# A change to a kernel

A Trainium2 kernel in Tile. Each change is traced through the code before it is run; then its result is given, and at the end why.

## The inputs

From the reference program:

~~~python
D_MODEL = 1024
BATCH = 1
SEQ = 1024
DEPTH = 1
CHUNK = 64
LEFT_CHUNKS = 8
BAND_CHUNKS = LEFT_CHUNKS + 1
BAND = BAND_CHUNKS * CHUNK
N_HEADS = 8
HEAD_DIM = 64
ATTN_WIDTH = N_HEADS * HEAD_DIM
MAX_REL = 128
N_REL = CHUNK + MAX_REL
ATTN_SCALE = 1.0 / math.sqrt(HEAD_DIM)
NEG_INF = -1e30
SSM_WIDTH = 512
SSM_GROUP = 16
SSM_GROUPS = SSM_WIDTH // SSM_GROUP
SSM_STATE = 64
DT_MIN = 0.001
DT_MAX = 0.1
NORM_EPS = 1e-6
IN_COLS = 4 * ATTN_WIDTH + 2 * SSM_WIDTH + 2 * D_MODEL
SPLITS = list(np.cumsum([ATTN_WIDTH, ATTN_WIDTH, ATTN_WIDTH, ATTN_WIDTH, SSM_WIDTH, SSM_WIDTH, D_MODEL])[:])
kernel_name = "hybrid_band_attn_s5_gated_block"
~~~

The reference program's inputs, by name, type and shape:

~~~text
x: float32 [1, 1024, 1024]
norm_gain: float32 [1, 1024]
w_in: float32 [1, 1024, 5120]
rel_bias: float32 [1, 8, 192]
ssm_a_re: float32 [1, 32, 64]
ssm_a_im: float32 [1, 32, 64]
ssm_log_dt: float32 [1, 32]
ssm_b_re: float32 [1, 32, 64, 16]
ssm_b_im: float32 [1, 32, 64, 16]
ssm_c_re: float32 [1, 32, 16, 64]
ssm_c_im: float32 [1, 32, 16, 64]
ssm_d: float32 [1, 512]
w_glu: float32 [1, 512, 1024]
b_glu: float32 [1, 1024]
w_attn_out: float32 [1, 512, 1024]
w_ssm_out: float32 [1, 512, 1024]
gate_bias: float32 [1, 2048]
w_out: float32 [1, 1024, 1024]
final_gain: float32 [1024]
~~~

## The kernel

This version passes the check below.

~~~python
import math
from contextlib import ExitStack
import concourse.bass as bass
import concourse.tile as tile
from concourse import mybir
from concourse._compat import with_exitstack
from concourse.masks import make_identity
F32 = mybir.dt.float32
F32R = mybir.dt.float32r
I32 = mybir.dt.int32
AF = mybir.ActivationFunctionType
ALU = mybir.AluOpType
PSUM = bass.MemoryType.PSUM
DRAM = bass.MemoryType.DRAM
P = 128
L = 1024
D = 1024
KT = D // P
HALF = 512
NH = 8
DH = 64
GC = 16
NS = 64
T8 = 8
NJ = L // T8
NP = 16
MAGIC = 12582912.0
RATE_SSM = 4.0
RATE_ATT = 1.0
ATT_ENG = [None, {mybir.EngineType.PE}, {mybir.EngineType.PE, mybir.EngineType.DVE}, {mybir.EngineType.PE, mybir.EngineType.DVE, mybir.EngineType.Activation}, {mybir.EngineType.PE, mybir.EngineType.Activation}]
FINE = 1
ATTM = 1
YP = 1
LAG = 2
STM = 1
SSMM = 0
SSM_STEPS = [10, 4, 4, 0, 2, 28, 22, 4]
XTB = 5
NU = 4
MV = 6
PLO = 1
PL = 1
PL0 = 1
NEWT = 1
NWARM = 20
HPV = 1
PATTERN = "STSTT"
VB = 8
NHOLD = 1
NPM = 3
NPB = 6
NGA = 5
WVP = 0
@with_exitstack
def trunk_kernel(ctx: ExitStack, tc: tile.TileContext, x, x_t, ng, w_m, w_v, bias, a_re, a_im, log_dt,
                 b_re, b_im, c_re, c_im, d_gc, w_glu, b_glu, w_ao, w_so, gate_b, w_out, fg, out):
    nc = tc.nc
    vec, act, pool, pe = nc.vector, nc.scalar, nc.gpsimd, nc.tensor
    const = ctx.enter_context(tc.tile_pool(name="const", bufs=1))
    h16 = ctx.enter_context(tc.tile_pool(name="h16", bufs=4))
    wp = ctx.enter_context(tc.tile_pool(name="wp", bufs=2))
    vp = ctx.enter_context(tc.tile_pool(name="vp", bufs=8))
    zp = ctx.enter_context(tc.tile_pool(name="zp", bufs=4))
    dr = ctx.enter_context(tc.tile_pool(name="dr", bufs=1, space=DRAM))
    ps_m = ctx.enter_context(tc.tile_pool(name="ps_m", bufs=NPM, space=PSUM))
    ps_2 = ctx.enter_context(tc.tile_pool(name="ps_2", bufs=5 - NPM, space=PSUM))
    ps_t = ctx.enter_context(tc.tile_pool(name="ps_t", bufs=2, space=PSUM))
    ps_v = ctx.enter_context(tc.tile_pool(name="ps_v", bufs=1, space=PSUM))
    def pm():
        return ps_m.tile([P, HALF], F32, tag="mm", name="mm")
    def pt():
        return ps_t.tile([P, HALF], F32, tag="pt", name="pt")
    ident = const.tile([P, P], F32, name="ident")
    make_identity(nc, ident)
    ones = const.tile([P, P], F32, name="ones")
    vec.memset(ones, 1.0)
    ng_c = const.tile([P, KT], F32, name="ng_c")
    wps = pt()
    for n in range(NWARM):
        pe.transpose(wps[:, :P], ident, ident)
    warm = const.tile([P, 1], F32, name="warm")
    vec.memset(warm, 0.0)
    act.activation(out=warm, in_=warm, func=AF.Sqrt)
    def tt(o, a, b, op, eng=None):
        (eng or vec).tensor_tensor(out=o, in0=a, in1=b, op=op)
    def ts(o, a, s1, op0, s2=None, op1=None, eng=None):
        if op1 is None:
            (eng or vec).tensor_scalar(out=o, in0=a, scalar1=s1, scalar2=None, op0=op0)
        else:
            (eng or vec).tensor_scalar(out=o, in0=a, scalar1=s1, scalar2=s2, op0=op0, op1=op1)
    def stt(o, a, s, b, op0, op1):
        vec.scalar_tensor_tensor(out=o, in0=a, scalar=s, in1=b, op0=op0, op1=op1)
    MUL, ADD, SUB = ALU.mult, ALU.add, ALU.subtract
    def split_hi(hi, src):
        act.activation(out=hi, in_=src, func=AF.Copy)
    def split_lo(lo, src, hi, eng=None):
        (eng or vec).tensor_tensor(out=lo, in0=src, in1=hi.bitcast(F32), op=SUB)
    def mm3(ps, lh, ll, rh, rl, first, last):
        pe.matmul(ps, lh, rh, start=first, stop=False)
        pe.matmul(ps, lh, rl, start=False, stop=False)
        pe.matmul(ps, ll, rh, start=False, stop=last)
    def rsqrt_mean(pool_, ss, n, eps, out=None):
        w = ss.shape[1]
        v = pool_.tile([P, 4], F32, tag="rs_v", name="rs_v")[:, :w]
        r = pool_.tile([P, 4], F32, tag="rs_r", name="rs_r")[:, :w]
        u = pool_.tile([P, 4], F32, tag="rs_u", name="rs_u")[:, :w]
        ts(v, ss, 1.0 / n, MUL, eps, ADD)
        vec.reciprocal(out=u, in_=v)
        act.activation(out=r, in_=u, func=AF.Sqrt)
        for _ in range(NEWT):
            if w == 1:
                stt(u, r, v, r, MUL, MUL)
            else:
                tt(u, r, r, MUL)
                tt(u, u, v, MUL)
            ts(u, u, -0.5, MUL, 1.5, ADD)
            o, r = r, r if out is None else out
            tt(r, o, u, MUL)
        return r
    def w_dma(src):
        def go():
            raw = wp.tile([P, D], F32, tag="w_raw", name="w_raw", bufs=1)
            nc.sync.dma_start(out=raw, in_=src)
            return raw
        return go
    def w_split(raw):
        hi = wp.tile([P, D], F32R, tag="w_hi", name="w_hi")
        lo = wp.tile([P, D], F32R, tag="w_lo", name="w_lo")
        split_hi(hi, raw)
        split_lo(lo, raw, hi)
        return hi.rearrange("p (k m) -> p k m", m=P), lo.rearrange("p (k m) -> p k m", m=P)
    class Stream:
        def __init__(self):
            self.w = None
            self.raw = None
        def start(self, task):
            self.w = task[1](task[0]())
        def run(self, tasks, after=None):
            for n, (_, _, run, ny) in enumerate(tasks):
                nxt = tasks[n + 1] if n + 1 < len(tasks) else after
                w, raw = self.w, None
                if nxt is not None:
                    with tc.high_priority():
                        raw = nxt[0]()
                for i, _ in enumerate(run(w)):
                    if i == max(ny // 2 - 1, 0) and nxt is not None:
                        with tc.high_priority():
                            self.w = nxt[1](raw)
                    yield
    stream = Stream()
    hT = []
    def proj(w, half):
        wh, wl = w
        ps = pm()
        sl = slice(half * HALF, (half + 1) * HALF)
        for k in range(KT):
            q, r = divmod(k, 4)
            mm3(ps, wh[:, k, :], wl[:, k, :], hT[0][q][:, r, sl], hT[1][q][:, r, sl], k == 0, k == KT - 1)
            if k % FINE == FINE - 1 and k < KT - 1:
                yield None
        yield ps
    def proj_task(src, evac):
        def run(w):
            for half in range(2):
                for ps in proj(w, half):
                    if ps is not None:
                        evac(half, ps)
                    yield
        return (w_dma(src), w_split, run, 2 * KT // FINE)
    def drive(main, back, rate):
        acc = 0.0
        for _ in main:
            acc += rate() if callable(rate) else rate
            while acc >= 1.0:
                next(back, None)
                acc -= 1.0
    sp = {}
    def ssm_params(tp, cpool):
        n2 = [P, NP]
        def ct(name, shape=n2):
            return cpool.tile(list(shape), F32, name=name)
        cnt = [0]
        blk = []
        def tmp(shape=n2, dt=F32):
            n = 1
            for z in shape[1:]:
                n *= z
            if not blk or cnt[0] + n > D:
                blk.append(tp.tile([P, D], F32, tag=("uu", "m", "el", "hs")[len(blk)], name="prm"))
                cnt[0] = 0
            v = blk[-1][:, cnt[0]:cnt[0] + n]
            cnt[0] += n
            if len(shape) == 3:
                v = v.rearrange("p (a b) -> p a b", a=shape[1])
            return v if dt == F32 else v.bitcast(dt)
        def exp_(o, xin):
            xc, k, r, p_, k1 = tmp(), tmp(), tmp(), tmp(), tmp()
            e1, e2 = tmp(n2, I32), tmp(n2, I32)
            ts(xc, xin, 173.0, ALU.min, -173.0, ALU.max)
            ts(k, xc, 1.4426950408889634, MUL, MAGIC, ADD)
            ts(k, k, -MAGIC, ADD)
            stt(r, k, -0.693359375, xc, MUL, ADD)
            stt(r, k, 2.12194440e-4, r, MUL, ADD)
            ts(p_, r, 1.0 / 5040.0, MUL)
            for c in (1.0 / 720, 1.0 / 120, 1.0 / 24, 1.0 / 6, 0.5, 1.0):
                stt(p_, p_, c, r, ADD, MUL)
            ts(k1, k, 0.5, MUL, MAGIC, ADD)
            ts(k1, k1, -MAGIC, ADD)
            tt(k, k, k1, SUB)
            ts(k1, k1, 127.0, ADD)
            ts(e1, k1, 8388608.0, MUL)
            ts(k, k, 127.0, ADD)
            ts(e2, k, 8388608.0, MUL)
            stt(o, p_, 1.0, e1.bitcast(F32), ADD, MUL)
            tt(o, o, e2.bitcast(F32), MUL)
        def cmul(orr, oi, ar, ai, br, bi, shape):
            t1, t2 = tmp(shape), tmp(shape)
            tt(t1, ar, br, MUL)
            tt(t2, ai, bi, MUL)
            tt(orr, t1, t2, SUB)
            t3, t4 = tmp(shape), tmp(shape)
            tt(t3, ar, bi, MUL)
            tt(t4, ai, br, MUL)
            tt(oi, t3, t4, ADD)
        lre, lim, ldt = tmp(), tmp(), tmp()
        bre, bim = tmp([P, NP, GC]), tmp([P, NP, GC])
        cre, cim = ct("c_re", [P, NP, GC]), ct("c_im", [P, NP, GC])
        for o, s in ((lre, a_re), (lim, a_im), (ldt, log_dt), (bre, b_re), (bim, b_im), (cre, c_re), (cim, c_im)):
            nc.scalar.dma_start(out=o, in_=s)
        dt, xr, mag, th = tmp(), tmp(), tmp(), tmp()
        exp_(dt, ldt)
        tt(xr, lre, dt, MUL)
        exp_(mag, xr)
        tt(th, lim, dt, MUL)
        k, r, r2, s, c = tmp(), tmp(), tmp(), tmp(), tmp()
        ts(k, th, 0.6366197723675814, MUL, MAGIC, ADD)
        ts(k, k, -MAGIC, ADD)
        stt(r, k, -1.5703125, th, MUL, ADD)
        stt(r, k, -4.8375129699707031e-4, r, MUL, ADD)
        stt(r, k, -7.5495243072509766e-8, r, MUL, ADD)
        stt(r, k, -2.5631600e-12, r, MUL, ADD)
        tt(r2, r, r, MUL)
        ts(s, r2, 2.7557319e-6, MUL)
        for cc in (-1.9841270e-4, 8.3333333e-3, -1.6666667e-1):
            stt(s, s, cc, r2, ADD, MUL)
        stt(s, s, 1.0, r, ADD, MUL)
        ts(c, r2, -2.7557319e-7, MUL)
        for cc in (2.4801587e-5, -1.3888889e-3, 4.1666667e-2, -0.5):
            stt(c, c, cc, r2, ADD, MUL)
        ts(c, c, 1.0, ADD)
        q, b2, sw, nsw, sg = tmp(), tmp(), tmp(), tmp(), tmp()
        ts(q, k, 0.25, MUL, -0.375, ADD)
        ts(q, q, MAGIC, ADD)
        ts(q, q, -MAGIC, ADD)
        stt(q, q, -4.0, k, MUL, ADD)
        ts(b2, q, 2.0, ALU.is_ge)
        stt(sw, b2, -2.0, q, MUL, ADD)
        ts(nsw, sw, -1.0, MUL, 1.0, ADD)
        cs, sn, t1, t2 = tmp(), tmp(), tmp(), tmp()
        tt(t1, s, nsw, MUL)
        tt(t2, c, sw, MUL)
        tt(sn, t1, t2, ADD)
        t3, t4 = tmp(), tmp()
        tt(t3, c, nsw, MUL)
        tt(t4, s, sw, MUL)
        tt(cs, t3, t4, ADD)
        ts(sg, b2, -2.0, MUL, 1.0, ADD)
        tt(sn, sn, sg, MUL)
        tt(sg, sw, b2, SUB)
        tt(sg, sg, sg, MUL)
        ts(sg, sg, -2.0, MUL, 1.0, ADD)
        tt(cs, cs, sg, MUL)
        pwr, pwi = ct("pwr", [P, 9, NP]), ct("pwi", [P, 9, NP])
        vec.memset(pwr[:, 0, :], 1.0)
        vec.memset(pwi[:, 0, :], 0.0)
        tt(pwr[:, 1, :], mag, cs, MUL)
        tt(pwi[:, 1, :], mag, sn, MUL)
        for n in (1, 2, 4):
            sh = [P, n, NP]
            cmul(pwr[:, n + 1:2 * n + 1, :], pwi[:, n + 1:2 * n + 1, :], pwr[:, 1:n + 1, :], pwi[:, 1:n + 1, :],
                 pwr[:, n:n + 1, :].broadcast_to(sh), pwi[:, n:n + 1, :].broadcast_to(sh), sh)
        nr, den, fr, fi = tmp(), tmp(), tmp(), tmp()
        ts(nr, pwr[:, 1, :], -1.0, ADD)
        ni = pwi[:, 1, :]
        tt(t1, lre, lre, MUL)
        tt(t2, lim, lim, MUL)
        tt(den, t1, t2, ADD)
        vec.reciprocal(out=den, in_=den)
        tt(t1, nr, lre, MUL)
        tt(t2, ni, lim, MUL)
        tt(fr, t1, t2, ADD)
        tt(fr, fr, den, MUL)
        tt(t3, ni, lre, MUL)
        tt(t4, nr, lim, MUL)
        tt(fi, t3, t4, SUB)
        tt(fi, fi, den, MUL)
        bbr, bbi = ct("bbr", [P, NP, GC]), ct("bbi", [P, NP, GC])
        sh = [P, NP, GC]
        cmul(bbr, bbi, fr.unsqueeze(2).broadcast_to(sh), fi.unsqueeze(2).broadcast_to(sh), bre, bim, sh)
        m8 = ct("m8")
        tt(m8, mag, mag, MUL)
        tt(m8, m8, m8, MUL)
        tt(m8, m8, m8, MUL)
        mur, mui = ct("mur", [P, 7, NP]), ct("mui", [P, 7, NP])
        def sqr(orr, oi, ar, ai):
            u1, u2, u3 = tmp(), tmp(), tmp()
            tt(u1, ar, ar, MUL)
            tt(u2, ai, ai, MUL)
            stt(u3, ar, 2.0, ai, MUL, MUL)
            g = tmp()
            tt(g, u1, u2, ADD)
            ts(g, g, -1.0, MUL, 2.0, ADD)
            tt(u1, u1, u2, SUB)
            tt(orr, u1, g, MUL)
            tt(oi, u3, g, MUL)
        x1, y1, x2, y2 = tmp(), tmp(), tmp(), tmp()
        sqr(x1, y1, cs, sn)
        sqr(x2, y2, x1, y1)
        sqr(mur[:, 0, :], mui[:, 0, :], x2, y2)
        for n in range(1, 7):
            sqr(mur[:, n, :], mui[:, n, :], mur[:, n - 1, :], mui[:, n - 1, :])
        dsb = ct("dsb", [GC, 2 * NP])
        nc.scalar.dma_start(out=dsb, in_=d_gc)
        ddg = ct("ddg", [GC, 2 * NP, GC])
        sh = [GC, 2 * NP, GC]
        tt(ddg, ident[:GC, :GC].unsqueeze(1).broadcast_to(sh), dsb.unsqueeze(2).broadcast_to(sh), MUL)
        sp.update(cre=cre, cim=cim, pwr=pwr, pwi=pwi, bbr=bbr, bbi=bbi, m8=m8, mur=mur, mui=mui, ddg=ddg)
    u_dr = [dr.tile([T8, P, NJ], F32, name=f"u_dr{b}") for b in range(4)]
    y_dr = [dr.tile([T8, P, NJ], F32, name=f"y_dr{b}") for b in range(4)]
    k_dr = [dr.tile([GC, 8, 2 * T8 - 1, GC], F32, name=f"k_dr{b}") for b in range(4)]
    def steps(n):
        for _ in range(SSM_STEPS[n]):
            yield
    def ssm_batch(b, sb, u_ready):
        pr = slice(4 * b, 4 * b + 4)
        v4 = "p a (t c) -> p a t c"
        def tmp(shape, i):
            z = sb.tile([P, 4 * 9 * GC], F32, tag=f"tmp{i}", name=f"tmp{i}")
            n = 1
            for s in shape[1:]:
                n *= s
            v = z[:, :n]
            if len(shape) == 4:
                return v.rearrange("p (a b c) -> p a b c", a=shape[1], b=shape[2])
            return v.rearrange("p (a b) -> p a b", a=shape[1])
        def cmul(orr, oi, ar, ai, br, bi, shape, conj=False):
            t1, t2 = tmp(shape, 0), tmp(shape, 1)
            tt(t1, ar, br, MUL)
            tt(t2, ai, bi, MUL)
            tt(orr, t1, t2, ADD if conj else SUB)
            t3, t4 = tmp(shape, 0), tmp(shape, 1)
            tt(t3, ai, br, MUL)
            tt(t4, ar, bi, MUL)
            tt(oi, t3, t4, SUB if conj else ADD)
        sh = [P, 4, T8, GC]
        er = sb.tile([P, 4, T8 * GC], F32, tag="er", name="er")
        ei = sb.tile([P, 4, T8 * GC], F32, tag="ei", name="ei")
        lam = [sp[n][:, 0:T8, pr].rearrange("p t g -> p g t").unsqueeze(3).broadcast_to(sh) for n in ("pwr", "pwi")]
        bb = [sp[n][:, pr, :].unsqueeze(2).broadcast_to(sh) for n in ("bbr", "bbi")]
        cmul(er.rearrange(v4, c=GC), ei.rearrange(v4, c=GC), lam[0], lam[1], bb[0], bb[1], sh)
        sh = [P, 4, 9, GC]
        qr = sb.tile([P, 4, 9 * GC], F32, tag="rr", name="qr")
        qi = sb.tile([P, 4, 9 * GC], F32, tag="ri", name="qi")
        lam = [sp[n][:, :, pr].rearrange("p t g -> p g t").unsqueeze(3).broadcast_to(sh) for n in ("pwr", "pwi")]
        cc = [sp[n][:, pr, :].unsqueeze(2).broadcast_to(sh) for n in ("cre", "cim")]
        cmul(qr.rearrange(v4, c=GC), qi.rearrange(v4, c=GC), lam[0], lam[1], cc[0], cc[1], sh)
        yield from steps(0)
        el = sb.tile([P, 4, 2, 2, NS], F32, tag="el", name="el")
        for hp in range(2):
            tp = pt().rearrange("p (a g r s) -> p a g r s", a=2, g=2, r=2)
            for a in range(2):
                for ri_, e in enumerate((er, ei)):
                    pe.transpose(tp[:, a, :, ri_, :], e[:, 2 * hp + a, :], ident)
            act.copy(out=el[:, 2 * hp:2 * hp + 2], in_=tp)
        qs = sb.tile([P, 4, 2, 9 * GC], F32, tag="qs", name="qs")
        bs = sb.tile([P, 4, 2, GC], F32, tag="bs", name="bs")
        for g in range(2):
            src = slice(64 * g, 64 * g + 64)
            act.copy(out=qs[0:64, :, g, :], in_=qr[src])
            act.mul(out=qs[64:128, :, g, :], in_=qi[src], mul=-1.0)
            act.copy(out=bs[0:64, :, g, :], in_=sp["bbr"][src, pr, :])
            act.copy(out=bs[64:128, :, g, :], in_=sp["bbi"][src, pr, :])
        yield from steps(2)
        kt = sb.tile([GC, 8, T8, GC], F32, tag="hs", name="kt")
        for hp in range(2):
            kp = pt()
            for i in range(4):
                a, g = 2 * hp + i // 2, i % 2
                pe.matmul(kp[:GC, i * P:(i + 1) * P], bs[:, a, g, :], qs[:, a, g, 0:P], start=True, stop=True)
            act.copy(out=kt[:, 4 * hp:4 * hp + 4].rearrange("c g t k -> c (g t k)"), in_=kp[:GC])
        tt(kt[:, :, 0, :], kt[:, :, 0, :], sp["ddg"][:, 8 * b:8 * b + 8, :], ADD)
        m = sb.tile([P, 8, T8, GC], F32, tag="m", name="m")
        nc.gpsimd.dma_start(out=k_dr[b][:, :, T8 - 1:, :], in_=kt)
        for r in range(T8):
            nc.gpsimd.dma_start(out=m[r * GC:(r + 1) * GC], in_=k_dr[b][:, :, r:r + T8, :])
        yield from steps(7)
        while not u_ready():
            yield
        uu = sb.tile([P, 8, NJ], F32, tag="uu", name="uu")
        nc.sync.dma_start(out=uu, in_=u_dr[b].rearrange("s (c g) j -> (s c) g j", g=8))
        tr = sb.tile([P, 4, NJ], F32, tag="tr", name="tr")
        ti = sb.tile([P, 4, NJ], F32, tag="ti", name="ti")
        vec.memset(tr[:, :, 0:1], 1.0)
        vec.memset(ti[:, :, 0:1], 0.0)
        for lv in range(7):
            n = 1 << lv
            sh = [P, 4, n]
            cmul(tr[:, :, n:2 * n], ti[:, :, n:2 * n], tr[:, :, 0:n], ti[:, :, 0:n],
                 sp["mur"][:, lv, pr].unsqueeze(2).broadcast_to(sh), sp["mui"][:, lv, pr].unsqueeze(2).broadcast_to(sh), sh)
        yield from steps(1)
        pe2 = [ps_2.tile([P, 4, NJ], F32, tag="s", name="b2") for _ in range(2)]
        for g in range(2):
            for a in range(4):
                pe.matmul(pe2[g][:, a, :], el[:, a, g].rearrange("p r s -> p (r s)"), uu[:, 2 * a + g, :],
                          start=True, stop=True)
        er = sb.tile([P, 4, NJ], F32, tag="er", name="sr")
        ei = sb.tile([P, 4, NJ], F32, tag="ei", name="si")
        for g in range(2):
            d = slice(64 * g, 64 * g + 64)
            act.copy(out=er[d], in_=pe2[g][0:64])
            act.copy(out=ei[d], in_=pe2[g][64:128])
        rr = sb.tile([P, 4, NJ], F32, tag="rr", name="rr")
        ri = sb.tile([P, 4, NJ], F32, tag="ri", name="ri")
        vec.memset(rr[:, :, 0:1], 0.0)
        vec.memset(ri[:, :, 0:1], 0.0)
        n = NJ - 1
        cmul(rr[:, :, 1:], ri[:, :, 1:], er[:, :, :n], ei[:, :, :n], tr[:, :, 1:], ti[:, :, 1:], [P, 4, n], conj=True)
        fr = sb.tile([P, 4, NJ], F32, tag="er", name="fr")
        fi = sb.tile([P, 4, NJ], F32, tag="ei", name="fi")
        for a in range(4):
            m8 = sp["m8"][:, 4 * b + a:4 * b + a + 1].broadcast_to([P, NJ])
            for o, i_ in ((fr, rr), (fi, ri)):
                vec.tensor_tensor_scan(out=o[:, a, :], data0=m8, data1=i_[:, a, :], initial=0.0, op0=MUL, op1=ADD)
        cmul(rr, ri, fr, fi, tr, ti, [P, 4, NJ])
        yield from steps(6)
        hs = sb.tile([P, 4, 2, NJ], F32, tag="hs", name="hs")
        for g in range(2):
            src = slice(64 * g, 64 * g + 64)
            act.copy(out=hs[0:64, :, g, :], in_=rr[src])
            act.copy(out=hs[64:128, :, g, :], in_=ri[src])
        yield from steps(3)
        yt = sb.tile([P, 8, NJ], F32, tag="yt", name="yt")
        for hp in range(2):
            py = pt()
            for i in range(4):
                a, g = 2 * hp + i // 2, i % 2
                o = py[:, i * P:(i + 1) * P]
                pe.matmul(o, m[:, 2 * a + g].rearrange("p t c -> p (t c)"), uu[:, 2 * a + g, :], start=True, stop=False)
                pe.matmul(o, qs[:, a, g, GC:], hs[:, a, g, :], start=False, stop=True)
            act.activation(out=yt[:, 4 * hp:4 * hp + 4, :].rearrange("p g j -> p (g j)"), in_=py, func=AF.Gelu_apprx_tanh)
        nc.sync.dma_start(out=y_dr[b].rearrange("t (c g) j -> (t c) g j", g=8), in_=yt)
        yield from steps(4)
    V, za = [], [None] * 4
    sb_cm = tc.tile_pool(name="ssm", bufs=1, side="right")
    sb = sb_cm.__enter__()
    xp_cm = tc.tile_pool(name="xp", bufs=1, side="right")
    xp = xp_cm.__enter__()
    xt = {}
    def load_x(i):
        a = vp.tile([P, D], F32, tag="v", name="x")
        nc.sync.dma_start(out=a, in_=x[i * P:(i + 1) * P, :])
        xt[i] = a
    xts = {}
    def load_xt(i, whole=True):
        xts[i] = vp.tile([P, KT, P], F32, tag="v", name="xt") if i == 5 else xp.tile([P, KT, P], F32, tag="xt", name="xt", bufs=XTB)
        if whole:
            nc.sync.dma_start(out=xts[i], in_=x_t[i])
    def load_xt_half(i, q):
        nc.sync.dma_start(out=xts[i][:, 4 * q:4 * q + 4, :], in_=x_t[i][:, 4 * q:4 * q + 4, :])
    wv, wv_h, wv_l = [], [], []
    def load_wv(i):
        raw = vp.tile([P, 2, HALF], F32, tag="v", name="wv_raw")
        nc.sync.dma_start(out=raw, in_=w_v[:, 2 * i:2 * i + 2, :])
        wv.append(raw)
    def new_wv(i):
        p_, t = (wp, ("w_hi", "w_lo")) if i < 2 else (zp, ("z", "z"))
        wv_h.append(p_.tile([P, 2, HALF], F32R, tag=t[0], name="wv_hi"))
        wv_l.append(p_.tile([P, 2, HALF], F32R, tag=t[1], name="wv_lo"))
    def hi_wv(i, j=slice(0, 2)):
        split_hi(wv_h[i][:, j, :], wv[i][:, j, :])
    def lo_wv(i, j=slice(0, 2), eng=None):
        split_lo(wv_l[i][:, j, :], wv[i][:, j, :], wv_h[i][:, j, :], eng)
    for j in range(2):
        hT.append([h16.tile([P, 4, L], F32R, tag="h16", name=f"hT{j}{q}") for q in range(2)])
    last_norm, last_sq = [None], [None]
    groups = {}
    def squares(tiles):
        g = groups[tiles] = xp.tile([P, 4], F32, tag="ss", name="ss", bufs=2)
        for j, i in enumerate(tiles):
            a = xt.pop(i)
            last_sq[0] = act.activation(out=a, in_=a, func=AF.Square, accum_out=g[:, j:j + 1])
    def root(tiles):
        n = len(tiles)
        inv = xp.tile([P, 4], F32, tag="inv" + str(tiles[0]), name="inv")[:, :n]
        rsqrt_mean(xp, groups[tiles][:, :n], D, 1e-6, inv)
        dg = xp.tile([P, 3, P], F32, tag="dg", name="dg")
        for j, i in enumerate(tiles):
            invs[i] = inv[:, j:j + 1]
            ts(dg[:, j, :], ident, inv[:, j:j + 1], MUL)
        groups[tiles] = dg
    bcs = {}
    def bcast(tiles):
        n = len(tiles)
        bc = pt()
        pe.matmul(bc[:, :n * P], ones, groups[tiles][:, :n, :].rearrange("p a b -> p (a b)"), start=True, stop=True)
        for j, i in enumerate(tiles):
            bcs[i] = bc[:, j * P:(j + 1) * P]
    def gain(i, q, eng=None):
        xg = xts[i][:, 4 * q:4 * q + 4, :]
        tt(xg, xg, ng_c[:, 4 * q:4 * q + 4].unsqueeze(2).broadcast_to([P, 4, P]), MUL, eng or pool)
    def half_x(i, q):
        return xts[i][:, 4 * q:4 * q + 4, :]
    def scale(i, q, bc):
        xg = half_x(i, q)
        last_norm[0] = vec.tensor_tensor(out=xg, in0=xg, in1=bc.unsqueeze(1).broadcast_to([P, 4, P]), op=MUL)
    def hi_h(i, q):
        split_hi(hT[0][q][:, :, i * P:(i + 1) * P], half_x(i, q))
    def lo_h(i, q, eng=None):
        sl = slice(i * P, (i + 1) * P)
        split_lo(hT[1][q][:, :, sl], half_x(i, q), hT[0][q][:, :, sl], eng)
    invs = [None] * KT
    def gains(i):
        gain(i, 0)
        gain(i, 1)
    def norm(i, eng=None):
        scale(i, 0, bcs[i])
        scale(i, 1, bcs[i])
        hi_h(i, 0)
        hi_h(i, 1)
        lo_h(i, 0, eng)
        lo_h(i, 1, eng)
    def v_prod(ps, i, k):
        sl = slice(i * P, (i + 1) * P)
        q, r = divmod(k, 4)
        mm3(ps, hT[0][q][:, r, sl], hT[1][q][:, r, sl], wv_h[k // 2][:, k % 2, :], wv_l[k // 2][:, k % 2, :],
            k == 0, k == KT - 1)
    def v_evac(ps, i):
        vt = vp.tile([P, NH, 2, DH], F32R, tag="v", name="vt")
        pv = ps.rearrange("p (h d) -> p h d", h=NH)
        if i < NU:
            act.activation(out=vt[:, :, 0, :], in_=pv, func=AF.Copy, scale=invs[i])
            stt(vt[:, :, 1, :], pv, invs[i], vt[:, :, 0, :].bitcast(F32), MUL, SUB)
        else:
            split_hi(vt[:, :, 0, :], pv)
            split_lo(vt[:, :, 1, :], pv, vt[:, :, 0, :])
        V.append(vt)
    def v_tile(i):
        ps = pm()
        for k in range(KT):
            v_prod(ps, i, k)
            yield
        v_evac(ps, i)
        yield
    def z_task(dst, i, src):
        def evac(half, ps):
            if half == 0:
                dst[i] = zp.tile([P, L], F32, tag="z", name="z")
            act.activation(out=dst[i][:, half * HALF:(half + 1) * HALF], in_=ps, func=AF.Silu)
        return proj_task(src, evac)
    u_done = [False] * 4
    def u_task(b):
        box = {}
        def evac(half, ps):
            if half == 0:
                box["us"] = sb.tile([P, T8, NJ], F32, tag="yt", name="us")
            us = box["us"]
            act.copy(out=us[:, :, half * 64:half * 64 + 64],
                     in_=ps.rearrange("c (j s) -> c s j", s=T8)[:, ::-1, :])
            if half == 1:
                nc.sync.dma_start(out=u_dr[b].rearrange("s p j -> p s j"), in_=us)
                u_done[b] = True
        return proj_task(w_m[b], evac)
    def ssm_all():
        yield from steps(5)
        zero = sb.tile([GC, 8, T8 - 1, GC], F32, tag="hs", name="zero")
        pool.memset(zero, 0.0)
        with tc.issue_after(last_sq[0].ins):
            for b in range(4):
                nc.scalar.dma_start(out=k_dr[b][:, :, 0:T8 - 1, :], in_=zero)
        for b in range(4):
            yield from ssm_batch(b, sb, lambda: u_done[b])
    qk_pools = [None, None]
    pairs = {}
    qk_done = set()
    def qk_tasks(p):
        hs = pairs[p] = [{}, {}]
        def evac_q(half, ps):
            if half == 0:
                bp = qk_pools[p % 2]
                ql = bp.tile([P, L], F32R, tag="blk", name="ql")
                for e in range(2):
                    hs[e]["ql"] = ql
                    hs[e]["qq"] = bp.tile([P, L], F32R, tag="blk", name="qq")
                    hs[e]["k2"] = bp.tile([P, L], F32R, tag="blk", name="k2")
            sl = slice(half * HALF, (half + 1) * HALF)
            for e in range(2):
                own, oth = slice(64 * e, 64 * e + 64), slice(64 - 64 * e, 128 - 64 * e)
                qq, ql = hs[e]["qq"], hs[e]["ql"]
                act.activation(out=qq[own, sl], in_=ps[own], func=AF.Copy, scale=0.125)
                act.activation(out=qq[oth, sl], in_=ps[own], func=AF.Copy, scale=0.125)
                stt(ql[own, sl], ps[own], 0.125, qq[own, sl].bitcast(F32), MUL, SUB)
        def evac_k(half, ps):
            sl = slice(half * HALF, (half + 1) * HALF)
            for e in range(2):
                own, oth = slice(64 * e, 64 * e + 64), slice(64 - 64 * e, 128 - 64 * e)
                k2 = hs[e]["k2"]
                act.activation(out=k2[own, sl], in_=ps[own], func=AF.Copy)
                tt(k2[oth, sl], ps[own], k2[own, sl].bitcast(F32), SUB)
            if half == 1:
                qk_done.add(p)
        return [proj_task(w_m[8 + 2 * p], evac_q), proj_task(w_m[9 + 2 * p], evac_k)]
    nc.scalar.dma_start(out=ng_c, in_=ng)
    u_tasks = [u_task(b) for b in range(4)]
    back = None
    ET = mybir.EngineType
    load_xt(0, False)
    load_xt(1, False)
    load_xt_half(0, 0)
    load_wv(0)
    load_xt_half(1, 0)
    load_wv(1)
    load_xt_half(0, 1)
    load_xt_half(1, 1)
    load_wv(2)
    load_wv(3)
    load_xt(2)
    load_x(0)
    load_x(1)
    load_xt(3)
    load_x(4)
    load_xt(4)
    load_x(2)
    load_x(3)
    load_x(5)
    load_xt(5)
    load_x(6)
    for i in range(4):
        new_wv(i)
    with tc.manual_schedule(engines={ET.PE, ET.DVE, ET.Activation, ET.Pool}) if STM else ExitStack():
        def head(i, q, eng=None):
            if eng != 0:
                gain(i, q, eng)
            hi_h(i, q)
            lo_h(i, q)
        gain(0, 0, vec)
        hi_h(0, 0)
        lo_h(0, 0)
        hi_wv(0, slice(0, 1))
        lo_wv(0, slice(0, 1))
        hi_wv(0, slice(1, 2))
        lo_wv(0, slice(1, 2))
        head(1, 0)
        pss = [pm(), pm()]
        for k in (0, 1):
            v_prod(pss[0], 0, k)
        for k in (0, 1):
            v_prod(pss[1], 1, k)
        hi_wv(1)
        lo_wv(1)
        for i in range(2):
            for k in (2, 3):
                v_prod(pss[i], i, k)
        head(0, 1)
        head(1, 1)
        for j in (2, 3):
            hi_wv(j)
            lo_wv(j)
            for i in range(2):
                for k in (2 * j, 2 * j + 1):
                    v_prod(pss[i], i, k)
    vps = pss + [None] * 6
    slow = pool if PLO else None
    todo = {
        (2, 0): lambda: (head(2, 0), head(2, 1)),
        (2, 1): lambda: (squares((0, 1)), root((0, 1)), gains(3), v_evac(vps[0], 0), v_evac(vps[1], 1), load_x(7), load_xt(6), load_xt(7)),
        (2, 6): lambda: (head(3, 0, 0), head(3, 1, 0)),
        (3, 0): lambda: (bcast((0, 1)), gains(4), squares((4,)), root((4,))),
        (3, 3): lambda: (bcast((4,)), norm(4), squares((2, 3, 5)), norm(0, slow), root((2, 3, 5))),
        (4, 4): lambda: (bcast((2, 3, 5)), gains(5), v_evac(vps[2], 2), norm(5), v_evac(vps[3], 3), norm(1, slow)),
        (5, 0): lambda: (squares((6, 7)), root((6, 7)), v_evac(vps[4], 4)),
        (5, 4): lambda: (bcast((6, 7)), gains(6), norm(6), norm(2, slow), gains(7)),
        (6, 0): lambda: (norm(7), v_evac(vps[5], 5), norm(3, slow)),
    }
    def products(i):
        for k in range(KT):
            f = todo.pop((i, k), None)
            if f:
                f()
            if k == 0:
                vps[i] = pm()
            v_prod(vps[i], i, k)
    with tc.manual_schedule(engines={ET.PE}) if STM else ExitStack():
        for i in range(2, MV):
            products(i)
    for i in range(MV, KT):
        if i == KT - 1:
            first_raw = u_tasks[0][0]()
            stream.w = u_tasks[0][1](first_raw)
        products(i)
    for i in range(6, KT):
        v_evac(vps[i], i)
    for f in todo.values():
        f()
    xp_cm.__exit__(None, None, None)
    with tc.issue_after(last_norm[0].ins), tc.issue_after(last_sq[0].ins):
        ssm_params(sb, sb)
    back = ssm_all()
    z_tasks = [z_task(za, m, w_m[4 + m]) for m in range(4)]
    qk0_cm = tc.tile_pool(name="blk0", bufs=5)
    qk_pools[0] = qk0_cm.__enter__()
    zs_dr = [dr.tile([P, L], F32, name=f"zs_dr{m}") for m in range(4)]
    def zs_task(m):
        box = {}
        def evac(half, ps):
            if half == 0:
                box["z"] = qk_pools[0].tile([P, L], F32, tag="blk", name="zst")
            z = box["z"]
            act.activation(out=z[:, half * HALF:(half + 1) * HALF], in_=ps, func=AF.Silu)
            if half == 1:
                nc.sync.dma_start(out=zs_dr[m], in_=z)
        return proj_task(w_m[16 + m], evac)
    tasks = u_tasks + z_tasks + [zs_task(m) for m in range(4)] + qk_tasks(0)
    nxt = qk_tasks(1)
    with tc.manual_schedule(engines=ATT_ENG[SSMM]) if SSMM else ExitStack():
        drive(stream.run(tasks, nxt[0]), back, RATE_SSM * FINE / 4)
        for _ in back:
            pass
    sb_cm.__exit__(None, None, None)
    qk1_cm = tc.tile_pool(name="blk1", reuse_waits="tile", bufs=5)
    qk_pools[1] = qk1_cm.__enter__()
    at_cm = tc.tile_pool(name="at", reuse_waits="tile", bufs=2)
    at = at_cm.__enter__()
    def load_bias(h):
        bt = at.tile([P, 640], F32, tag="bias", name="bias")
        nc.sync.dma_start(out=bt, in_=bias[h])
        pool.memset(bt[0:64, 576:640], -1e30)
        pool.memset(bt[64:128, 0:64], -1e30)
        return bt
    def scores(h, i, bt, probs):
        hd = pairs[h // 2][h % 2]
        e = h % 2
        own = slice(64 * e, 64 * e + 64)
        nk = min(i, 4) + 1
        w, k0 = nk * P, (i - nk + 1) * P
        qsl = slice(i * P, (i + 1) * P)
        nb, cw = (2, w // 2) if nk == 5 else (1, w)
        pr = at.tile([P, 640], F32, tag="p", name="p", bufs=NPB)
        mx = at.tile([P, 2], F32, tag="mx", name="mx", bufs=4)
        sm = at.tile([P, 1], F32, tag="sm", name="sm", bufs=4)
        for c in range(nb):
            ps = ps_2.tile([P, HALF], F32, tag="s", name="s")[:, :cw]
            ksl = slice(k0 + c * cw, k0 + (c + 1) * cw)
            pe.matmul(ps, hd["qq"][:, qsl], hd["k2"][:, ksl], start=True, stop=False)
            pe.matmul(ps, hd["ql"][own, qsl], hd["k2"][own, ksl], start=False, stop=True)
            vec.tensor_tensor_reduce(out=pr[:, c * cw:(c + 1) * cw], in0=ps,
                                     in1=bt[:, 640 - w + c * cw:640 - w + (c + 1) * cw],
                                     scale=1.0, scalar=-3.0e38, op0=ADD, op1=ALU.max, accum_out=mx[:, c:c + 1])
        if nb == 2:
            ts(mx[:, 0:1], mx[:, 0:1], mx[:, 1:2], ALU.max, -1.0, MUL)
        else:
            ts(mx[:, 0:1], mx[:, 0:1], -1.0, MUL)
        act.activation(out=pr[:, :w], in_=pr[:, :w], func=AF.Exp, bias=mx[:, 0:1], accum_out=sm)
        vec.reciprocal(out=sm, in_=sm)
        pool.tensor_scalar(out=pr[:, :w], in0=pr[:, :w], scalar1=sm, scalar2=1.0, op0=MUL, op1=MUL)
        probs[h, i] = pr
    last_turn, last_act = [None], [None]
    class Values:
        def __init__(self):
            self.turned = []
        def turn(self, h, i, blocks, first, last):
            if first:
                self.po = ps_v.tile([P, HALF], F32, tag="pv", name="pv")
            tp = pt()
            n = 0
            for kt_, qs_ in blocks:
                for q in qs_:
                    k = kt_ - max(q - 4, 0)
                    last_turn[0] = pe.transpose(tp[:, n:n + P], probs[h, q][:, k * P:(k + 1) * P], ident).ins
                    n += P
            th = at.tile([P, HALF], F32R, tag="th", name="th", bufs=PL + 1)
            tl = at.tile([P, HALF], F32R, tag="tl", name="tl", bufs=PL + 1)
            with tc.high_priority(HPV):
                split_hi(th[:, :n], tp[:, :n])
                split_lo(tl[:, :n], tp[:, :n], th[:, :n])
            self.turned.append((h, i, blocks, self.po, first, last, th, tl))
        def prod(self):
            h, i, blocks, po, first, last, th, tl = self.turned.pop(0)
            c0 = 0
            for n, (kt_, qs_) in enumerate(blocks):
                w = len(qs_) * P
                o = po[:, (qs_[0] % 4) * P:(qs_[0] % 4) * P + w]
                lhs = V[kt_][:, h].rearrange("p r d -> p (r d)")
                cs = slice(c0, c0 + w)
                c0 += w
                pe.matmul(o, lhs, th[:, cs], start=first and n == 0, stop=False)
                pe.matmul(o, lhs, tl[:, cs], start=False, stop=last and n == len(blocks) - 1)
            if last:
                own = slice(64 * (h % 2), 64 * (h % 2) + 64)
                z = za[h // 2]
                sl = slice((i // 4) * HALF, (i // 4 + 1) * HALF)
                y = at.tile([P, HALF], F32, tag="y", name="y", bufs=1)
                last_act[0] = act.copy(out=y[own], in_=po[64:128]).ins
                tt(y[own], po[0:64], y[own], ADD)
                tt(z[own, sl], z[own, sl], y[own], MUL, pool if YP else vec)
    gb = const.tile([P, 2 * KT], F32, name="gb")
    nc.scalar.dma_start(out=gb, in_=gate_b)
    bg = const.tile([P, KT], F32, name="bg")
    nc.scalar.dma_start(out=bg, in_=b_glu)
    mg = [None] * KT
    def ga_task(m, bp):
        def evac(half, ps):
            if half == 0:
                mg[m] = bp().tile([P, L], F32, tag="blk", name="mg")
            o = mg[m][:, half * HALF:(half + 1) * HALF]
            act.activation(out=o, in_=ps, func=AF.Identity, bias=gb[:, m:m + 1])
        return proj_task(w_m[20 + m], evac)
    ga = [ga_task(m, lambda: qk_pools[0]) for m in range(5)] + [ga_task(m, lambda: qk_pools[1]) for m in range(5, KT)]
    probs = {}
    bts = {}
    def turns(i):
        if i == 0:
            return [[(0, [0, 1]), (1, [1])]]
        if i == 2:
            return [[(0, [2, 3]), (1, [2, 3])], [(2, [2, 3]), (3, [3])]]
        return [[(i - 3, [i, i + 1]), (i - 2, [i, i + 1])], [(i - 1, [i, i + 1]), (i, [i, i + 1])],
                [(i - 4, [i]), (i + 1, [i + 1])]]
    def attention():
        vals = Values()
        def score(u):
            for q in range(2):
                h, i = u // 4, 2 * (u % 4) + q
                if h not in bts:
                    bts[h] = load_bias(h)
                scores(h, i, bts[h], probs)
                yield
        def value(u):
            h, i = u // 4, 2 * (u % 4)
            gr = turns(i)
            for n, g in enumerate(gr):
                vals.turn(h, i, g, i % 4 == 0 and n == 0, i % 4 == 2 and n == len(gr) - 1)
                yield
            for q in range(2):
                del probs[h, i + q]
        for u in range(4 * NH + LAG):
            sc = score(u) if u < 4 * NH else iter(())
            va = value(u - LAG) if u >= LAG else iter(())
            while u < 4 * NH and u // 8 not in qk_done:
                yield
            for c in PATTERN:
                if c == "S":
                    if next(sc, sc) is not sc:
                        yield
                else:
                    if next(va, va) is not va:
                        yield
                    if len(vals.turned) > PL - 1 + (c == "T" and PL0):
                        vals.prod()
                        yield
            for _ in va:
                assert False
            for _ in sc:
                assert False
        while vals.turned:
            vals.prod()
            yield
    att = attention()
    tasks = nxt
    man = tc.manual_schedule(engines=ATT_ENG[ATTM]) if ATTM else ExitStack()
    with man:
        for p in range(4):
            nxt = qk_tasks(p + 2) if p < 2 else ga[:NGA] if p < 3 else ga[NGA:NGA + 1] + [None]
            units = 52 + (-14 if p == 0 else 14 if p == 3 else 0) * LAG / 2
            drive(stream.run(tasks, nxt[0]), att, RATE_ATT * units / (len(tasks) * 2 * KT / FINE))
            tasks = nxt
        for _ in att:
            pass
    at_cm.__exit__(None, None, None)
    rest_cm = tc.tile_pool(name="rest", reuse_waits="tile", bufs=2)
    rest = rest_cm.__enter__()
    def split_y(raws):
        hs, ls = [], []
        for r in raws:
            hi = vp.tile([P, L], F32R, tag="v", name="y_hi")
            lo = vp.tile([P, L], F32R, tag="v", name="y_lo")
            split_hi(hi, r)
            split_lo(lo, r, hi)
            hs.append(hi)
            ls.append(lo)
        return hs, ls
    def o_dma(src):
        def go():
            raw = rest.tile([P, HALF], F32, tag="o_raw", name="o_raw")
            nc.sync.dma_start(out=raw, in_=src)
            return raw
        return go
    def o_split(raw):
        hi = rest.tile([P, HALF], F32R, tag="o_hi", name="o_hi")
        lo = rest.tile([P, HALF], F32R, tag="o_lo", name="o_lo")
        split_hi(hi, raw)
        split_lo(lo, raw, hi)
        return hi.rearrange("p (k m) -> p k m", m=P), lo.rearrange("p (k m) -> p k m", m=P)
    def o_task(src, y, evac):
        def run(w):
            yh, yl = y
            for half in range(2):
                ps = pm()
                sl = slice(half * HALF, (half + 1) * HALF)
                for k in range(4):
                    mm3(ps, w[0][:, k, :], w[1][:, k, :], yh[k][:, sl], yl[k][:, sl], k == 0, k == 3)
                evac(half, ps)
                yield
        return (o_dma(src), o_split, run, 2)
    def a_task(m, y):
        def evac(half, ps):
            sl = slice(half * HALF, (half + 1) * HALF)
            with tc.issue_after(last_act[0]):
                act.activation(out=mg[m][:, sl], in_=mg[m][:, sl], func=AF.Sigmoid)
            tt(mg[m][:, sl], ps, mg[m][:, sl], MUL)
        return o_task(w_ao[m], y, evac)
    def gs_tasks(m, y):
        sgs = {}
        def evac_g(half, ps):
            sgs[half] = rest.tile([P, HALF], F32, tag="sg", name="sg", bufs=6)
            act.activation(out=sgs[half], in_=ps, func=AF.Sigmoid, bias=gb[:, KT + m:KT + m + 1])
        def evac(half, ps):
            sl = slice(half * HALF, (half + 1) * HALF)
            tt(sgs[half], ps, sgs[half], MUL)
            tt(mg[m][:, sl], mg[m][:, sl], sgs[half], ADD)
        return [proj_task(w_m[28 + m], evac_g), o_task(w_so[m], y, evac)]
    ya, ys = [[], []], [[], []]
    zs = [None] * 4
    yg = [[], []]
    def glu_tasks(m):
        sgs = {}
        def evac_b(half, ps):
            sgs[half] = rest.tile([P, HALF], F32, tag="sg", name="sg", bufs=6)
            act.activation(out=sgs[half], in_=ps, func=AF.Sigmoid, bias=bg[:, 4 + m:5 + m])
        def evac_a(half, ps):
            sl = slice(half * HALF, (half + 1) * HALF)
            if half == 0:
                zs[m] = zp.tile([P, L], F32, tag="z", name="zs")
                nc.sync.dma_start(out=zs[m], in_=zs_dr[m])
            stt(sgs[half], ps, bg[:, m:m + 1], sgs[half], ADD, MUL)
            tt(zs[m][:, sl], zs[m][:, sl], sgs[half], MUL)
        return [o_task(w_glu[4 + m], yg, evac_b), o_task(w_glu[m], yg, evac_a)]
    gs = [gs_tasks(m, ys) for m in range(KT)]
    glu = [t for m in range(4) for t in glu_tasks(m)]
    seq = ga[NGA:] + [a_task(m, ya) for m in range(KT)] + [gs[0][0]]
    tail = [gs[1][0]]
    for m in range(KT):
        tail.append(gs[m][1])
        if m + 2 < KT:
            tail.append(gs[m + 2][0])
    hs, ls = split_y(za)
    ya[0].extend(hs)
    ya[1].extend(ls)
    gen = stream.run(seq, glu[0])
    for _ in range(4 * KT // FINE):
        if NHOLD:
            with tc.issue_after(last_turn[0]):
                next(gen)
        else:
            next(gen)
    for _ in gen:
        pass
    for b in range(4):
        yr = rest.tile([P, T8, NJ], F32, tag="yr", name="yr")
        nc.sync.dma_start(out=yr, in_=y_dr[b].rearrange("t p j -> p t j"))
        src = yr.rearrange("c t j -> c j t")
        hi = vp.tile([P, L], F32R, tag="v", name="g_hi")
        lo = vp.tile([P, L], F32R, tag="v", name="g_lo")
        v3 = "c (j t) -> c j t"
        split_hi(hi.rearrange(v3, t=T8), src)
        split_lo(lo.rearrange(v3, t=T8), src, hi.rearrange(v3, t=T8))
        yg[0].append(hi)
        yg[1].append(lo)
    for _ in stream.run(glu, tail[0]):
        pass
    hs, ls = split_y(zs)
    ys[0].extend(hs)
    ys[1].extend(ls)
    wo_h, wo_l = [None] * KT, [None] * KT
    big = []
    def load_wo(k):
        raw = rest.tile([P, D], F32, tag="yr", name="wo_raw")
        nc.sync.dma_start(out=raw, in_=w_out[k * P:(k + 1) * P, :])
        if k < 2:
            hi, lo = (zp.tile([P, D], F32R, tag="z", name="wo_z") for _ in range(2))
        elif k < 3:
            hi, lo = (qk_pools[1].tile([P, D], F32R, tag="blk", name="wo_b") for _ in range(2))
        else:
            if not big:
                big.extend(h16.tile([P, 4, D], F32R, tag="h16", name="wo_h") for _ in range(4))
            j = k - 3
            hi, lo = big[j // 4][:, j % 4, :], big[2 + j // 4][:, j % 4, :]
        split_hi(hi, raw)
        split_lo(lo, raw, hi)
        wo_h[k], wo_l[k] = hi, lo
    for n, _ in enumerate(stream.run(tail)):
        if n in (20, 26, 32):
            load_wo((n - 20) // 6)
        if n == 4 * 7 + 2 * 6 - 1:
            for k in range(3, KT):
                load_wo(k)
    rest_cm.__exit__(None, None, None)
    with tc.tile_pool(name="fin", reuse_waits="tile", bufs=2) as fin:
        fg_b = fin.tile([P, D], F32, name="fg_b", bufs=1)
        nc.scalar.dma_start(out=fg_b, in_=fg.partition_broadcast(P))
        for i in range(KT):
            sl = slice(i * P, (i + 1) * P)
            xi = fin.tile([P, D], F32, tag="x", name="x")
            nc.sync.dma_start(out=xi, in_=x[sl, :])
            mh = wp.tile([P, KT, P], F32R, tag="w_hi", name="mh")
            ml = wp.tile([P, KT, P], F32R, tag="w_lo", name="ml")
            for k in range(KT):
                split_hi(mh[:, k, :], mg[k][:, sl])
                split_lo(ml[:, k, :], mg[k][:, sl], mh[:, k, :])
            o = fin.tile([P, D], F32, tag="o", name="o")
            ss = fin.tile([P, 2], F32, tag="ss", name="ss")
            def add_x(n, ps):
                cs = slice(n * HALF, (n + 1) * HALF)
                tt(xi[:, cs], ps, xi[:, cs], ADD)
                act.activation(out=o[:, cs], in_=xi[:, cs], func=AF.Square, accum_out=ss[:, n:n + 1])
            pss = [pm(), pm()]
            if i == 0:
                for k in range(KT):
                    for n in range(2):
                        cs = slice(n * HALF, (n + 1) * HALF)
                        mm3(pss[n], mh[:, k, :], ml[:, k, :], wo_h[k][:, cs], wo_l[k][:, cs], k == 0, k == KT - 1)
                for n in range(2):
                    add_x(n, pss[n])
            else:
                for n in range(2):
                    cs = slice(n * HALF, (n + 1) * HALF)
                    for k in range(KT):
                        mm3(pss[n], mh[:, k, :], ml[:, k, :], wo_h[k][:, cs], wo_l[k][:, cs], k == 0, k == KT - 1)
                    add_x(n, pss[n])
            tt(ss[:, 0:1], ss[:, 0:1], ss[:, 1:2], ADD)
            inv = rsqrt_mean(fin, ss[:, 0:1], D, 1e-6)
            for n in range(2):
                cs = slice(n * HALF, (n + 1) * HALF)
                stt(o[:, cs], xi[:, cs], inv, fg_b[:, cs], MUL, MUL)
                (nc.sync, nc.scalar)[n].dma_start(out=out[sl, cs], in_=o[:, cs])
    qk1_cm.__exit__(None, None, None)
    qk0_cm.__exit__(None, None, None)
_INS = ["x", "x_t", "ng", "w_m", "w_v", "bias", "a_re", "a_im", "log_dt", "b_re", "b_im", "c_re", "c_im", "d_gc",
        "w_glu", "b_glu", "w_ao", "w_so", "gate_b", "w_out", "fg"]
def _layout(inp):
    import numpy as np
    g = {k: np.asarray(v) for k, v in inp.items()}
    w_in = g["w_in"][0]
    mt = lambda w: np.ascontiguousarray(
        w.reshape(w.shape[0] // P, P, w.shape[1] // P, P).transpose(2, 1, 0, 3).reshape(w.shape[1] // P, P, -1))
    wt = mt(w_in)
    perm = np.arange(P).reshape(8, GC).T.ravel()
    wt[16:20] = wt.reshape(40, P, KT, P)[16:20][..., perm].reshape(4, P, D)
    glu = g["w_glu"][0].reshape(4, P, -1)[:, perm].reshape(HALF, -1)
    order = ([16, 17, 18, 19] + [12, 13, 14, 15] + [0, 4, 1, 5, 2, 6, 3, 7] + [20, 21, 22, 23]
             + list(range(24, 40)))
    idx = np.clip(512 + np.arange(P)[:, None] - np.arange(640)[None, :], -63, 128) + 63
    st = lambda a: np.ascontiguousarray(
        a.reshape(NP, 2, NS, -1).transpose(1, 2, 0, 3).reshape(P, NP, -1))
    ldt = np.broadcast_to(g["ssm_log_dt"][0][:, None], (2 * NP, NS))
    colsp = lambda v: np.ascontiguousarray(v.reshape(-1, P).T)
    return {
        "x": np.ascontiguousarray(g["x"][0]),
        "x_t": np.ascontiguousarray(g["x"][0].reshape(KT, P, KT, P).transpose(0, 3, 2, 1)),
        "ng": colsp(g["norm_gain"][0]),
        "w_m": np.ascontiguousarray(wt[order]),
        "w_v": np.ascontiguousarray(w_in[:, 1024:1536].reshape(KT, P, HALF).transpose(1, 0, 2)),
        "bias": np.ascontiguousarray(g["rel_bias"][0][:, idx]),
        "a_re": st(g["ssm_a_re"][0])[:, :, 0].copy(),
        "a_im": st(g["ssm_a_im"][0])[:, :, 0].copy(),
        "log_dt": st(ldt)[:, :, 0].copy(),
        "b_re": st(g["ssm_b_re"][0]),
        "b_im": st(g["ssm_b_im"][0]),
        "c_re": st(g["ssm_c_re"][0].transpose(0, 2, 1)),
        "c_im": st(g["ssm_c_im"][0].transpose(0, 2, 1)),
        "d_gc": np.ascontiguousarray(g["ssm_d"][0].reshape(2 * NP, GC).T),
        "w_glu": mt(glu),
        "b_glu": colsp(g["b_glu"][0]),
        "w_ao": mt(g["w_attn_out"][0]),
        "w_so": mt(g["w_ssm_out"][0]),
        "gate_b": colsp(g["gate_bias"][0]),
        "w_out": g["w_out"][0],
        "fg": g["final_gain"],
    }
def kernel(**inputs):
    import concourse.bacc as _bacc
    import concourse.tile as _tile
    from concourse import mybir as _mybir
    from concourse.bass_utils import run_bass_kernel_spmd as _run
    lay = _layout(inputs)
    nc = _bacc.Bacc("TRN2", target_bir_lowering=False, num_devices=1)
    arrays, args = {}, []
    for name in _INS:
        a = lay[name]
        arrays[f"in_{name}_dram"] = a
        args.append(nc.dram_tensor(f"in_{name}_dram", a.shape, _mybir.dt.from_np(a.dtype), kind="ExternalInput").ap())
    args.append(nc.dram_tensor("out_0_dram", (L, D), F32, kind="ExternalOutput").ap())
    with _tile.TileContext(nc, schedule_with_timeline_sim=True) as tc:
        trunk_kernel(tc, *args)
    r = _run(nc, [arrays], core_ids=[0])
    return r.results[0]["out_0_dram"].reshape(1, L, D)
~~~

## The check

Each version is built for the chip and then run in the instruction-level simulator with its race detector on. The run must end, and the outputs must be finite and agree with the reference within bounds. A version can fail by a data race, a semaphore race, a deadlock, NaN or inf, wrong values, a read of memory that it has not written, or a refusal by the build. The simulator fills memory that was never written with NaN and refuses most reads of bytes that still belong to an earlier tile. Tile gives a tile its slot at its first write; tiles of one tag take their slots in the order in which the code first writes them, while other ready work may be reordered; a deadlock over slots is found when the kernel is built.

## Change 1, to the kernel above

~~~diff
--- before.py
+++ after.py
@@ -462,7 +462,8 @@
         xt[i] = a
     xts = {}
     def load_xt(i, whole=True):
-        xts[i] = vp.tile([P, KT, P], F32, tag="v", name="xt") if i == 5 else xp.tile([P, KT, P], F32, tag="xt", name="xt", bufs=XTB)
+        p_, t, n = (vp, "v", None) if i == 5 else (sb, ("hs", "el")[i - 6], None) if i > 5 else (xp, "xt", XTB)
+        xts[i] = p_.tile([P, KT, P], F32, tag=t, name="xt", bufs=n)
         if whole:
             nc.sync.dma_start(out=xts[i], in_=x_t[i])
     def load_xt_half(i, q):
@@ -629,10 +630,10 @@
     load_xt(3)
     load_x(4)
     load_xt(4)
+    load_x(5)
+    load_xt(5)
     load_x(2)
     load_x(3)
-    load_x(5)
-    load_xt(5)
     load_x(6)
     for i in range(4):
         new_wv(i)
@@ -674,12 +675,12 @@
         (2, 0): lambda: (head(2, 0), head(2, 1)),
         (2, 1): lambda: (squares((0, 1)), root((0, 1)), gains(3), v_evac(vps[0], 0), v_evac(vps[1], 1), load_x(7), load_xt(6), load_xt(7)),
         (2, 6): lambda: (head(3, 0, 0), head(3, 1, 0)),
-        (3, 0): lambda: (bcast((0, 1)), gains(4), squares((4,)), root((4,))),
-        (3, 3): lambda: (bcast((4,)), norm(4), squares((2, 3, 5)), norm(0, slow), root((2, 3, 5))),
-        (4, 4): lambda: (bcast((2, 3, 5)), gains(5), v_evac(vps[2], 2), norm(5), v_evac(vps[3], 3), norm(1, slow)),
-        (5, 0): lambda: (squares((6, 7)), root((6, 7)), v_evac(vps[4], 4)),
-        (5, 4): lambda: (bcast((6, 7)), gains(6), norm(6), norm(2, slow), gains(7)),
-        (6, 0): lambda: (norm(7), v_evac(vps[5], 5), norm(3, slow)),
+        (3, 0): lambda: (squares((4,)), root((4,)), gains(4)),
+        (3, 3): lambda: (bcast((4,)), norm(4), squares((5,)), root((5,)), gains(5), squares((2, 3)), root((2, 3))),
+        (4, 2): lambda: (bcast((5,)), norm(5), v_evac(vps[2], 2), v_evac(vps[3], 3), squares((6, 7)), root((6, 7)), gains(6), gains(7)),
+        (5, 2): lambda: (bcast((6, 7)), norm(6), norm(7), v_evac(vps[4], 4)),
+        (5, 5): lambda: (bcast((0, 1)), norm(0, slow), norm(1, slow)),
+        (6, 0): lambda: (bcast((2, 3)), norm(2, slow), norm(3, slow), v_evac(vps[5], 5)),
     }
     def products(i):
         for k in range(KT):
~~~

### Trace

1. The diff, hunk by hunk.
 - `load_xt`: `xts[6]` and `xts[7]` leave xp tag "xt" for sb tags "hs" and "el". `xts[5]` stays in vp tag "v". 0 to 4 stay in xp with `bufs=XTB`.
 - Load order: `load_x(5); load_xt(5)` now come before `load_x(2); load_x(3)`, all on vp tag "v" and the sync queue.
 - `todo`: the group (2,3,5) is split into (5,) and (2,3). `bcast((0, 1))` moves from (3,0) to (5,5). The norms of 0 to 3 move late, and norms 5, 6 and 7 move early. Tags involved are "ss", "inv5" (new), "dg", "pt", "v" and "mm".

2. `load_xt` shapes. `[P, KT, P]` F32 is 1024 elements, 4096 bytes per partition. Tag "hs" holds `[P, 4, 2, NJ]`, also 1024 elements, and "el" holds `[P, 4, 2, 2, NS]`, 1024 elements. The shared slots do not grow. The index `("hs", "el")[i - 6]` is evaluated only for i > 5, so i = 6 gives "hs" and i = 7 gives "el". For i = 5, `bufs=None` reaches `vp.tile`; the printed lines do not show that call's default, so this is left there.

3. Does the later use of "hs" and "el" collide with `xts[6]` and `xts[7]`? The next owners are the `prm` blocks of `ssm_params`, written after `products(7)`. The last readers of the xt tiles are `lo_h` inside `norm(6), norm(7)` at (5,2), earlier in the code and independent of `ssm_params`. The release of each xt tile comes from those readers, so this place closes. Closing xp before `ssm_params` leaves sb open beneath it.

4. Tag "v", 8 slots. First writes in order: wv0, wv1, wv2, wv3, x0, x1, x4, x5 fill all eight. Then xt5, x2, x3, x6 take the slots freed by the four `hi_wv`/`lo_wv` pairs in the first manual section. vt0 and vt1 take those of x0 and x1, freed by `squares((0, 1))`, which stands before `v_evac(vps[0], 0)`. x7 takes x4's slot once `squares((4,))` has run, and that reads only x4. vt2 and vt3 can take x5 and x2, from squares at (3,3). vt4 to vt7 take x3, x6, x7 and xt5. No member of this chain waits for a later one by itself.

5. PSUM tag "mm", three slots. `pss[0]`, `pss[1]` and `vps[2]` are the first three. `vps[3]` needs `v_evac` 0, and `vps[4]` needs `v_evac` 1, both at (2,1). `vps[5]` at (5,0) needs `v_evac` 2 at (4,2), and `vps[6]` needs `v_evac` 3, same place. `vps[7]` needs `v_evac` 4 at (5,2). `invs[2]` and `invs[3]` come from `root((2, 3))` at (3,3), before `v_evac(vps[2], 2)` reads them. This closes.

6. Data order of h. Products 0 to 3 read the unnormalised planes. `norm(0)` and `norm(1)` at (5,5), `norm(2)` and `norm(3)` at (6,0), overwrite them afterwards. `norm(4)` at (3,3) precedes products 4, `norm(5)` at (4,2) precedes products 5, `norm(6)` and `norm(7)` at (5,2) precede products 6 and 7. Each of 4 to 7 is gained once, before its norm. The values would come out right if the schedule exists.

7. Tag "dg". The lines are `xp = ... tile_pool(name="xp", bufs=1, side="right")` and, in `root`, `dg = xp.tile([P, 3, P], F32, tag="dg", name="dg")`. No `bufs` is given, so there is one slot. Each `root` writes a fresh tile with `ts(dg[:, j, :], ident, inv[:, j:j + 1], MUL)`, and its reader is the matmul in `bcast`: `pe.matmul(bc[:, :n * P], ones, groups[tiles][:, :n, :]...)`. With one slot, each `bcast` has to come before the next `root`.
 - Before the change: root(0,1), bcast(0,1), root(4), bcast(4), root(2,3,5), bcast(2,3,5), root(6,7), bcast(6,7). The alternation is strict.
 - After: root(0,1) at (2,1); root(4) at (3,0); bcast(4), root(5), root(2,3) at (3,3); bcast(5), root(6,7) at (4,2); bcast(6,7) at (5,2); bcast(0,1) at (5,5); bcast(2,3) at (6,0).

8. Question: can dg(4) get the slot before `bcast((0, 1))`? dg(0,1) has the slot from (2,1). Its release depends on all its accessors, and one of them is the matmul of `bcast((0, 1))`, now at (5,5). So the first write of dg(4), a DVE `tensor_scalar`, waits for that matmul.

9. Question: may the scheduler pull that matmul forward? The loop `for i in range(2, MV)` with MV = 6 runs under `tc.manual_schedule(engines={ET.PE})`, STM being 1. Both (3,3) and (5,5) lie inside it, so PE keeps written order: bcast(4), products 3 from k = 3, products 4, products 5 to k = 4, then bcast(0,1). bcast(4) reads dg(4).
 The cycle is therefore: write of dg(4) waits for the release of dg(0,1); that release waits for the bcast(0,1) matmul; that matmul stands behind the bcast(4) matmul on PE; and bcast(4) waits for the write of dg(4).

10. Could another resource loosen it? "dg" has no second slot, and the `bufs=2` of "ss" concerns only the sums. "inv0", "inv4", "inv5", "inv2" and "inv6" are separate tags, so they do not matter. The same fault repeats: root(5) and root(2,3) are written back to back at (3,3), while bcast(2,3) is at (6,0), after bcast(5) and bcast(6,7). Products 4 would also need `norm(4)`, which needs `bcs[4]`, so PE has a second reason to stop.

11. Remaining places. "pt" has two banks. bcast(4) is read by `norm(4)`, bcast(5) by `norm(5)`, bcast(6,7) by norms 6 and 7, each soon after its creation; no extra live tile. `last_norm` becomes the scale of `norm(3)` and `last_sq` the square of x7; both exist before `tc.issue_after`. The extra "inv5" tile is 16 bytes of data per partition; `XTB` is unchanged.

12. Weighing. The moves of xt6 and xt7, the load order, the h planes and the PSUM turns hold. The single "dg" slot does not: three groups are made live at once, and PE order is fixed by hand. The cycle holds on every schedule, with no dependence on timing, and the slot allocator should meet it while the kernel is built. The forecast is a deadlock over the "dg" slot, at the first write of the (4,) group.

Verdict before the run: it deadlocks (chance of passing: 3 in 100).

### Result

The version deadlocked.

~~~text
DeadlockException: Deadlock detected!
Tile tr_1484 (needed by I-1486, InstMemset from kernel.py::403) is waiting for a slot of tag 'tr' (without tag= or offset=, a tile's tag is its name) of pool 'ssm' (bufs=1); all of that tag's slots are held by tr_1087.
Tile ti_1485 (needed by I-1487, InstMemset from kernel.py::404) is waiting for a slot of tag 'ti' (without tag= or offset=, a tile's tag is its name) of pool 'ssm' (bufs=1); all of that tag's slots are held by ti_1088.
Tile w_raw_833 (needed by I-834, InstDMACopy from kernel.py::123) is waiting for a slot of tag 'w_raw' (without tag= or offset=, a tile's tag is its name) of pool 'wp' (bufs=1); all of that tag's slots are held by w_raw_567.
Tile dg_338 (needed by I-339, InstTensorScalarPtr from kernel.py::88) is waiting for a slot of tag 'dg' (without tag= or offset=, a tile's tag is its name) of pool 'xp' (bufs=1); all of that tag's slots are held by dg_284.
Tile w_hi_569 (needed by I-571, InstActivation from kernel.py::95) is waiting for a slot of tag 'w_hi' (without tag= or offset=, a tile's tag is its name) of pool 'wp' (bufs=2); all of that tag's slots are held by wv_hi_175, wv_hi_177.
If the tiles on a line above must be live at the same time, raise bufs= for their tag or give some of them another tag.
  line 1102, in kernel: with _tile.TileContext(nc, schedule_with_timeline_sim=True) as tc:
~~~

## Trying a fix

Steps 7 to 9 found this fault. The message's `dg_338`, written by I-339, is the (4,) group's tile; `dg_284`, holding the only slot at `bufs=1`, is the (0, 1) group's. The new order needs three slots; two-block tiles suffice, as no group exceeds two.

~~~diff
--- before.py
+++ after.py
@@ -495,5 +495,5 @@
         inv = xp.tile([P, 4], F32, tag="inv" + str(tiles[0]), name="inv")[:, :n]
         rsqrt_mean(xp, groups[tiles][:, :n], D, 1e-6, inv)
-        dg = xp.tile([P, 3, P], F32, tag="dg", name="dg")
+        dg = xp.tile([P, 2, P], F32, tag="dg", name="dg", bufs=3)
         for j, i in enumerate(tiles):
             invs[i] = inv[:, j:j + 1]
~~~

With three slots, dg(4) needs no release, dg(2,3) waits only for bcast(4), and dg(6,7) for bcast(5); both matmuls stand earlier on PE. The tag grows from 1536 to 3072 bytes per partition. A recount puts the open pools near 211,600 of about 212,800 bytes, where three-block tiles would likely overrun. Tight space and a fault hidden later in the late norms are the remaining risks, and both look smaller than the gain. Chance of passing: 83 in 100.

The patched version passed the check.

The run confirms that three two-block slots let the build order the code and that the values hold; the patched version was not run on a chip. It leaves the space sum and the claimed overrun of three-block tiles unproven, since neither was measured. The patch cures the fault for the check and keeps the whole change. It gives up 1536 bytes per partition and any group of three tiles. The order needs three slots only while the tiles are written in `root`: writing each `dg` tile in `bcast`, just before its matmul, would restore the alternation with one slot, but that version was not run.

## Why change 1 failed

A tile takes its tag's slot at first write, and the slot is freed only after all accessors. The check states the first half; the second is how Tile releases a tile, and the message's holder agrees with it. Before the change, strict alternation of `root` and `bcast` protected the single slot. The `w_hi`, `w_raw`, `tr` and `ti` lines are likely knock-on waits of later stalled work.

On a chip. The build stops while the instructions are being ordered, so no program exists and nothing reaches a chip.

The trace in hindsight. The forecast of a deadlock was right, and steps 7 to 9 decided it.

Step 1 is false in "The norms of 0 to 3 move late": `norm(3)` stays at (6,0), while `norm(0)`, `norm(1)` and `norm(2)` move.

Step 10's further conflict over `root((2, 3))` bears on the size of the repair: the groups (0, 1), (2, 3) and (6, 7) are all written before `bcast((6, 7))`, so two slots would still deadlock with the writes left in `root`. The patched version's third slot meets it.

Step 2 left the `bufs=None` default open. The patched version passed with those lines, so the builder accepts it. The same pass bears out what steps 3 to 6 conclude, for the simulator.

To carry over. When a consumer is moved later past other producer and consumer pairs of the same tag, list the tag's first writes and last reads in code order and compare the live count with `bufs`, especially where the reading engine is under a manual schedule.
